# A change to a kernel

A Trainium2 kernel in raw Bass. Each change is traced through the code before it is run; then its result is given, and at the end why.

## The inputs

From the reference program:

~~~python
D_MODEL = 1024
BATCH = 1
SEQ = 256
DEPTH = 2
D_MIX = D_MODEL
CONV_W = D_MIX // 4
CONV_K = 31
POOL_W = D_MIX // 4
POOL_WINDOWS = (2, 4, 8, 16)
POOL_G = 4
POOL_GW = POOL_W // POOL_G
HEAD_DIM = 64
ATTN_W = D_MIX // 2
N_HEADS = ATTN_W // HEAD_DIM
IDX_HEADS = 4
IDX_DIM = 64
TOPK_MAX = 256
Q_BLOCK = 128
ROPE_THETA = 10000.0
PLE_DIM = 256
EPS = 1e-6
SPLITS = (CONV_W, CONV_W, CONV_W,
          POOL_W, POOL_W,
          ATTN_W, ATTN_W, ATTN_W, ATTN_W,
          IDX_HEADS * IDX_DIM, IDX_DIM, IDX_HEADS)
D_IN = 3 * CONV_W + 2 * POOL_W + 4 * ATTN_W + IDX_HEADS * IDX_DIM + IDX_DIM + IDX_HEADS
CTX_LEN = 256
GRID_W = 64
NEG_INF = -1e30
GLA_HEADS = 6
GLA_DK = 32
GLA_DV = 64
GLA_LOWRANK = 16
GLA_TAU = 16.0
GLA_CHUNK = 16
ROPE_BASE = 10000.0
SC_WIDTH = 256
SC_GROUPS = 4
NA_HEADS = 6
NA_DH = 64
NA_WIN_ROWS = 8
NA_WIN_COLS = 16
FFN_DIM = 2816
GLA_QK = GLA_HEADS * GLA_DK
GLA_V = GLA_HEADS * GLA_DV
NA_W = NA_HEADS * NA_DH
_drawn_inputs = setup_inputs
def setup_inputs(seed=0):
    out = dict(first_inputs(seed))
    for name, value in second_inputs(seed + 1).items():
        if name != "x":
            out[name + "_2"] = value
    return out
def setup_inputs(seed=0):
    import zlib
    import numpy as np
    out = dict(_drawn_inputs(seed))
    spreads = {}
    factors = {'conv_dw_b': 4.73,
     'conv_ln_b': 8.0,
     'conv_pw_b': 5.814,
     'pool_b': 6.271,
     'gla_wg2_fw_2': 2.916,
     'gla_bg_fw_2': 8.0,
     'gla_wg2_bw_2': 2.872,
     'gla_bg_bw_2': 8.0,
     'gla_norm_g_2': 6.386,
     'sc_conv_b_2': 8.0,
     'na_rpb_2': 64.0,
     'ffn_conv_b_2': 7.119,
     'norm_ffn_g_2': 2.962}
    for name, (base, spread) in spreads.items():
        noise = np.random.default_rng([zlib.crc32(name.encode()), seed]).standard_normal(out[name].shape)
        drawn = base * np.exp(spread * noise) if base else spread * noise
        out[name] = __import__('jax').numpy.asarray(drawn.astype(out[name].dtype))
    for name, factor in factors.items():
        out[name] = (out[name] * factor).astype(out[name].dtype)
    return out
~~~

## The kernel

This version passes the check below. Parts that the changes do not touch are left out, as marked.

~~~python
from contextlib import ExitStack
import numpy as np
import concourse.bass as bass
from concourse import mybir
F32 = mybir.dt.float32
F32R = mybir.dt.float32r
ALU = mybir.AluOpType
ACT = mybir.ActivationFunctionType
AX_X = mybir.AxisListType.X
P = 128
T = 256
TC = 512
TT = T // P
NTOK = TC // P
D = 1024
KS = D // P
DEPTH = 2
UNIT = 1024
EPS = 1e-6
# ... lines 20 to 36 left out
CTX_SUMS_AT = 6
# ... lines 38 to 49 left out
FT = FFN // P
# ... lines 51 to 91 left out
def stream():
    widths, native, beside = [], [], []
    def add(ws, unsplit=False):
# ... lines 95 to 135 left out
def layout(names):
    out, at = {}, 0
    for name, n in names:
# ... lines 139 to 145 stand in the diff
def build(nc, ws, prm, crep, cc, c1, c2, xt, ptin, mat1, wgp, nab, out):
    with ExitStack() as ctx:
        sems = {}
        def S(name):
            if name not in sems:
                sems[name] = ctx.enter_context(nc.semaphore(name))
            return sems[name]
        def sb(stack, name, shape, dt=F32):
            return stack.enter_context(nc.sbuf_tensor(name, shape, dt))
        X = sb(ctx, "X", [P, KS, TC])
# ... lines 156 to 160 left out
        CST = sb(ctx, "CST", [P, NCC])
        PRM = sb(ctx, "PRM", [P, NPC])
        MOD = sb(ctx, "MOD", [P, DEPTH, 48, 2])
        GM = sb(ctx, "GM", [P, KS, 2])
# ... lines 165 to 170 stand in the diff
            return CST[:, a:a + n]
# ... lines 172 to 201 left out
        MS1 = sb(st, "MS1", [P, 4, T])
# ... lines 203 to 220 left out
        GS = sb(mix, "GS", [P, 4, 24])
# ... lines 222 to 245 left out
        TB2 = sb(st, "TB2", [P, KS, TC])
# ... lines 247 to 255 left out
        bank = [ctx.enter_context(nc.psum_tensor(f"bank{i}", [P, 512], F32)) for i in range(8)]
# ... lines 257 to 310 left out
            def nth(self, name, k=1):
                self.seen[name] = self.seen.get(name, 0) + k
                return self.seen[name]
# ... lines 314 to 321 left out
        def ends_pair(it, uc=False):
# ... lines 323 to 416 left out
        def _(pe):
# ... lines 418 to 446 left out
                                           cst("sel")[:, 0:2 * tiles], start=True, stop=True)
# ... lines 448 to 527 left out
            def first_values():
# ... lines 529 to 547 left out
                units = {}
# ... lines 549 to 564 left out
            def half_sums(c, sq):
                b, last = 4 + c, sq.shape[1] - 1
                if b in held:
                    pe.wait_ge(*held[b])
                if c == 0:
# ... lines 570 to 576 stand in the diff
                                               start=(k == 0 and t == 0), stop=(k == last and t == TT - 1))
                ins.then_inc(S("ms_ready"), 1)
                read_by(b, "ms_eps")
            def half_spread(c):
                b = 4 + c
                pe.wait_ge(S("r_tok"), me.nth("r_tok"))
# ... lines 583 to 586 left out
                ins.then_inc(S("r_spread"), 1)
                if c == 1:
                    held[4] = held[5] = (S("t_ready"), me.nth("t_ready", 2 * KS))
            def last_tile_by_halves(slabs, rhs, sq, spread_at):
                units, b0 = [], me.next_tile()
# ... lines 592 to 614 left out
            def pair_by_halves():
# ... lines 616 to 621 left out
                for i, (s, c) in enumerate(HALF_ORDER):
# ... lines 623 to 626 left out
                    given = ("l_split", "x_split")[c]
# ... lines 628 to 638 left out
            def values_by_halves():
                def part(u, c, done, between=None):
                    hi, lo = units[u]
                    given = ("l_split", "x_split")[c]
# ... lines 643 to 660 left out
                units = {}
# ... lines 662 to 681 left out
            def stats_behind(m, n, sq):
                if m < KS - 1:
                    return
# ... lines 685 to 696 stand in the diff
                ins.then_inc(S("ms_ready"), 1)
                read_by(4, "ms_eps")
            def attention(items, score, p, pt_bank, out, uc=False, between=None):
# ... lines 700 to 722 left out
                                ins = nc.tensor.transpose(bank[b][:, c0 + k * P:c0 + (k + 1) * P], p[:, j % 3, e, k * P:(k + 1) * P], cst("ident"))
# ... lines 724 to 761 left out
            def spread_scales(given, done, n=TT):
                pe.wait_ge(S(given), me.nth(given))
                pe.wait_ge(*held[4])
                for t in range(n):
                    ins = nc.tensor.transpose(bank[4][:, t * P:(t + 1) * P], GR[:, 3, t:t + 1].broadcast_to([P, P]), cst("ident"))
                ins.then_inc(S(done), 1)
# ... lines 768 to 883 left out
                        ins = nc.tensor.matmul(bank[b][:, 0:T], cst("ones256"), src[:, k, :], start=(k == 0), stop=(k == 1))
# ... lines 885 to 965 left out
            for l in range(DEPTH):
# ... lines 967 to 1031 left out
                            ins = nc.tensor.transpose(bank[b][:, k * P:(k + 1) * P], KX[:, j, k * P:(k + 1) * P], cst("ident"))
# ... lines 1033 to 1119 left out
                            ins = nc.tensor.matmul(bank[4][:, 6 * i + 2 * k:6 * i + 2 * k + 2], OM[:, k, i * P:(i + 1) * P], cst("blk2"),
                                                   start=True, stop=True)
# ... lines 1122 to 1210 left out
                for m in range(KS):
# ... lines 1212 to 1219 stand in the diff
                for m in range(KS - 1 if uc else KS):
                    fm(FT, n, lambda s: (HHI[:, s, 0:n], HLO[:, s, 0:n]), "wo_freed", "hid_split" if m == 0 else None)
                if uc:
# ... lines 1223 to 1227 left out
        def _(act):
            me = Side(act, "act")
            split = 0
            def A(out, in_, func=ACT.Copy, **kw):
                return nc.scalar.activation(out, in_, func, **kw)
# ... lines 1233 to 1243 left out
            def rest(n=1):
                for _ in range(n):
                    me.u += 1
                    split_to(me.u + AHEAD)
# ... lines 1248 to 1255 left out
            def shift_hi(l, n, shift, rests=()):
                for s in range(KS):
                    if s in rests:
                        rest()
                    for c in range(n // T):
                        w = slice(c * T, (c + 1) * T)
                        act.wait_ge(S("t_ready"), me.nth("t_ready"))
                        A(NHI[:, s, w], TB2[:, s, w], ACT.Identity, bias=MOD[:, l, shift + s, c:c + 1]).then_inc(S("xh_ready"), 1)
            def copy_rows(b, tiles=1):
# ... lines 1265 to 1267 left out
                    act.wait_ge(S("cols_ready"), me.nth("cols_ready"))
# ... lines 1269 to 1282 stand in the diff
                    if i == sq_at:
                        act.wait_ge(S("wo_freed"), me.nth("wo_freed"))
                        A(sq[:, sq.shape[1] - 1, T:TC], X[:, KS - 1, T:TC], ACT.Square).then_inc(S("sq_ready"), 1)
                    if i in rests:
                        rest()
# ... lines 1288 to 1294 stand in the diff
            def residual(n, units, sq, halves=False):
                ring = sq.shape[1]
                for m in range(KS + 2):
                    if halves and m == KS + 1:
# ... lines 1299 to 1311 stand in the diff
                            act.wait_ge(S("sq_used"), 2 * summed[0] + (m - 4) // 2)
                        k = min(KS, ring) - 2 + m - KS
                        A(sq[:, k, 0:n], X[:, m - 2, 0:n], ACT.Square).then_inc(S("sq_ready"), 1)
                summed[0] += 1
                me.tile += KS
            def unscaled_hi(l, s):
                A(NHI[:, s, 0:T], X[:, s, 0:T], ACT.Identity, scale=prm_col(f"norm{l}", s)).then_inc(S("xh_ready"), 1)
            def split_hi(n, src, o, given, slabs=range(KS), first=0):
                for s in slabs:
                    act.wait_ge(S(given), me.nth(given))
# ... lines 1322 to 1351 left out
            for l in range(DEPTH):
                if l == 0:
                    for k in range(KS // 2):
# ... lines 1355 to 1357 left out
# ... lines 1358 to 1364 stand in the diff
                for s in range(KS):
                    if s in (2, 5, 7):
                        rest()
# ... lines 1368 to 1371 left out
                    if s == 0:
                        act.wait_ge(S("r_spread"), l + 1)
                        A(MS1[:, 3, :], bank[4][:, 0:T]).then_inc(S("r_copied"), 1)
                    act.wait_ge(S("t_ready"), me.nth("t_ready"))
                    A(NHI[:, s, T:TC], Y1[:, s, :]).then_inc(S("xh_ready"), 1)
                act.wait_ge(S("r_tok"), me.nth("r_tok"))
# ... lines 1378 to 1399 left out
                def beside(t):
                    if t == 2:
                        for qt in range(TT):
                            act.wait_ge(S("wi_ready"), me.nth("wi_ready"))
                            A(WI[:, qt, :], bank[6 + qt][:, 64:64 + IDXH]).then_inc(S("wi_freed"), 1)
                    if l > 0 and t == 0:
                        act.wait_ge(S("ld_ctx"), 16)
                    if l > 0 and 1 <= t <= 4:
                        A(PL[:, 2 * t - 2:2 * t, :], X[:, 2 * t - 2:2 * t, T:TC], ACT.Square).then_inc(S("csq_ready"), 1)
# ... lines 1409 to 1418 left out
                for t in range(UNDIVIDED):
# ... lines 1420 to 1422 left out
                    A(Z[:, t, :], Z[:, t, :], ACT.Identity, bias=prm_col(f"bin{l}", t)).then_inc(S("z_freed"), 1)
                    beside(t)
                for t in range(UNDIVIDED, NZ1):
# ... lines 1426 to 1430 left out
                    A(Z[:, t, :], bank[t % 4 if t < ATTEND_FROM - 1 else t % 2][:, 0:T], ACT.Identity,
                      bias=prm_col(f"bin{l}", t)).then_inc(S("z_freed"), 1)
# ... lines 1433 to 1435 left out
                    if t == ROW_GROUP_AT - 1:
# ... lines 1437 to 1443 stand in the diff
# ... lines 1444 to 1477 left out
                    if t == 23:
                        act.wait_ge(S("pv_done"), 8 * l + 8)
                        out(1)
                        silu("cgate", 0, 2)
                me.seen["pv_done"] = 8 * (l + 1)
                silu("pgate", 2, 2)
                guess(MS1[:, 0, :], MS1[:, 2, :], "cvar_eps")
                def ple(u, tiles):
                    for j in tiles:
                        if j < 3:
# ... lines 1488 to 1516 left out
                for m in range(KS + 2):
# ... lines 1518 to 1527 left out
                    if l > 0 and m < KS:
# ... lines 1529 to 1535 stand in the diff
            me.seen["z_freed"] = NZ1 * DEPTH
            for l in range(DEPTH):
                uc = l < DEPTH - 1
                n = TC if uc else T
                seqs = 2 if uc else 1
# ... lines 1541 to 1658 left out
                for k in range(3):
                    act.wait_ge(S("gpv_done"), me.nth("gpv_done"))
# ... lines 1661 to 1667 stand in the diff
                            A(NHI[:, 3 + k, 0:n], ZB[:, Z2["scx"] + k, 0:n]).then_inc(S("xh_ready"), 1)
# ... lines 1669 to 1679 left out
                softmax(items2(uc), L2, PT2, ST2, 1.0, done2, False, end_of_gated)
# ... lines 1681 to 1687 stand in the diff
                    if p < FT:
                        for w in range(2):
# ... lines 1690 to 1693 left out
                            A(CF[:, w, p % 3, 0:n], bank[me.next_tile()][:, 0:n], ACT.Identity,
                              bias=prm_col(f"fb{l}", j), scale=prm_col(f"fw{l}", 2 * FT + j)).then_inc(S("centre_ready"), 1)
# ... lines 1696 to 1701 left out
                    if p >= 2:
                        act.wait_ge(S("hid_ready"), me.nth("hid_ready"))
# ... lines 1704 to 1710 stand in the diff
            V = nc.vector
# ... lines 1712 to 1722 left out
            def rest(n=1):
                for _ in range(n):
                    me.u += 1
                    split_to(me.u + AHEAD)
            def unit(n=1):
                rest(n)
# ... lines 1729 to 1743 stand in the diff
                at = min(2 * (m - 5), sq.shape[1] - 2)
                dve.wait_ge(S("sq_ready"), me.nth("sq_ready", 2 if m == KS - 2 else 1))
                if m == KS - 1:
                    dve.wait_ge(S("sq_used"), me.nth("sq_used"))
# ... lines 1748 to 1758 stand in the diff
                V.tensor_scalar(GR[:, 0, 0:nt], bank[4][:, 0:nt], EPS, None, ALU.add).then_inc(S("ms_eps"), 1)
                rsqrt(*(GR[:, i, 0:nt] for i in (0, 2, 1, 3)), "r_tok")
                dve.wait_ge(S("r_spread"), me.nth("r_spread"))
            def gather_squares(k):
                dve.wait_ge(S("sq_ready"), me.nth("sq_ready", 2 if k == 1 else 1))
                V.tensor_tensor(Y1[:, 0:2, :], Y1[:, 0:2, :], Y1[:, 2 * k:2 * k + 2, :], ALU.add).then_inc(S("sq_sum"), 1)
                dve.wait_ge(S("sq_sum"), me.nth("sq_sum"))
            def divide(l, t):
                dve.wait_ge(S("unit_done"), (4 + NZ1 + 2 + 2 * KS) * l + 4 + t + 1)
                V.tensor_tensor(Z[:, t, :], bank[t][:, 0:T], MS1[:, 3, :], ALU.mult).then_inc(S("zr_ready"), 1)
# ... lines 1769 to 1772 left out
            def split_lo(n, src, o, done, slabs=range(KS)):
                for s in slabs:
                    dve.wait_ge(S("xh_ready"), me.nth("xh_ready"))
                    V.tensor_tensor(NLO[:, s, o:o + n], src[:, s, 0:n], NHI[:, s, o:o + n].bitcast(F32), ALU.subtract).then_inc(S(done), 1)
# ... lines 1777 to 1833 left out
            for l in range(DEPTH):
                if l == 0:
                    dve.wait_ge(S("ld_gain"), 16)
                    for k in range(KS // 2):
# ... lines 1838 to 1840 left out
                        if k > 0:
                            gather_squares(k)
                rest(2 if l == 0 else 1)
                dve.wait_ge(S("ms_ready"), me.nth("ms_ready"))
                V.tensor_scalar(GR[:, 0, 0:TT], bank[4][:, 0:TT], EPS, None, ALU.add).then_inc(S("ms_eps"), 1)
                rsqrt(*(GR[:, i, 0:TT] for i in (0, 2, 1, 3)), "r_tok")
                if l > 0:
                    rest()
                for s in range(KS + 1):
                    if s in (2, 5, 7):
                        rest()
                    if s == 0:
                        dve.wait_ge(S("r_copied"), l + 1)
                    if s < KS:
                        V.scalar_tensor_tensor(Y1[:, s, :], X[:, s, 0:T], prm_col(f"norm{l}", s), MS1[:, 3, :],
                                               ALU.mult, ALU.mult).then_inc(S("t_ready"), 1)
# ... lines 1857 to 1897 left out
                        V.tensor_tensor(sc, sc, causal, ALU.add).then_inc(S("dve_chain"), 1)
# ... lines 1899 to 1905 left out
                        V.tensor_scalar(MB[:, qt, 0:nk], sc, -2.0e38, -1.0e30, ALU.is_gt, ALU.mult).then_inc(S("dve_chain"), 1)
                        dve.wait_ge(S("dve_chain"), me.nth("dve_chain"))
                        V.tensor_tensor(MB[:, qt, 0:nk], MB[:, qt, 0:nk], causal, ALU.add).then_inc(S("dve_chain"), 1)
# ... lines 1909 to 1951 left out
                for t in range(NZ1):
# ... lines 1953 to 1966 left out
                    if l > 0 and t == CTX_SUMS_AT - 1:
                        dve.wait_ge(S("csq_ready"), KS // 2)
                        for n in (4, 2):
                            V.tensor_tensor(PL[:, 0:n, :], PL[:, 0:n, :], PL[:, n:2 * n, :], ALU.add).then_inc(S("csq_sum"), 1)
                            dve.wait_ge(S("csq_sum"), me.nth("csq_sum"))
                    if l > 0 and t == CTX_SUMS_AT + 1:
                        dve.wait_ge(S("csum_ready"), 1)
                        V.tensor_scalar(GR[:, 0, 0:TT], bank[4][:, 0:TT], EPS, None, ALU.add).then_inc(S("csum_eps"), 1)
                    if l > 0 and t == CTX_SUMS_AT + 2:
                        rsqrt(*(GR[:, i, 0:TT] for i in (0, 2, 1, 3)), "rc_tok")
                    if t == 7:
                        dve.wait_ge(S("glu_ready"), l + 1)
                        dve.wait_ge(S("z_freed"), zb + Z1["val"] + 2)
# ... lines 1980 to 2011 left out
                def lows(src, slabs, first):
                    for m in slabs:
                        dve.wait_ge(S("xh_ready"), me.nth("xh_ready"))
                        V.tensor_tensor(NLO[:, first + m, 0:T], src[:, m, :], NHI[:, first + m, 0:T].bitcast(F32),
                                        ALU.subtract).then_inc(S("y_split"), 1)
                split_to(me.u + 1 + AHEAD)
                dve.wait_ge(S("cstat_ready"), me.nth("cstat_ready"))
                V.tensor_scalar(MS1[:, 0, :], bank[5][:, 0:T], EPS, None, ALU.add).then_inc(S("cvar_eps"), 1)
                rsqrt(MS1[:, 0, :], MS1[:, 2, :], MS1[:, 1, :], MS1[:, 3, :])
                V.tensor_tensor(CV[:], CV[:], bc(MS1[:, 3, :], 2), ALU.mult).then_inc(S("cn_ready"), 1)
                rest(2)
                lows(OB, range(4), 4)
# ... lines 2024 to 2031 left out
                if l > 0:
# ... lines 2033 to 2035 left out
                    V.tensor_tensor(GF[:], GM[:, :, 0], prm_col("fin1", 0, KS), ALU.mult).then_inc(S("gf_made"), 1)
# ... lines 2037 to 2053 left out
                for m in range(KS):
                    rest()
                    dve.wait_ge(S("gate_freed"), me.nth("gate_freed"))
                    V.tensor_tensor(PL[:, m, :], PL[:, m, :], SG[:, m % 2, :], ALU.mult).then_inc(S("dve_chain"), 1)
                    dve.wait_ge(S("dve_chain"), me.nth("dve_chain"))
                    V.tensor_tensor(X[:, m, 0:T], X[:, m, 0:T], PL[:, m, :], ALU.add).then_inc(S("x_new"), 1)
# ... lines 2060 to 2070 left out
                    unscaled_lo(1, KS - 1)
                else:
                    me.nth("sq_ready", KS // 2)
            rest()
            dve.wait_ge(S("ms_ready"), me.nth("ms_ready"))
            sums = bank[4][:, 0:2 * TT].rearrange("p (t k) -> p t k", k=2)
            V.tensor_scalar(GR[:, 0, TT:], sums[:, :, 0], EPS, None, ALU.add).then_inc(S("dve_chain"), 1)
            dve.wait_ge(S("dve_chain"), me.nth("dve_chain"))
            V.scalar_tensor_tensor(GR[:, 0, 0:TT], GR[:, 0, TT:], EPS, sums[:, :, 1], ALU.mult, ALU.add).then_inc(S("ms_eps"), 1)
            rsqrt(*(GR[:, i, :] for i in (0, 2, 1, 3)), "r_tok")
            me.seen["r_spread"] = DEPTH + 1
            dve.wait_ge(S("r_spread"), DEPTH + 1)
            me.seen["t_ready"] = KS * DEPTH
            for s in range(KS + 1):
                if s == 6:
                    rest()
                if s < KS:
                    V.scalar_tensor_tensor(TB2[:, s, 0:T], X[:, s, 0:T], GF[:, s:s + 1], bank[4][:, 0:T],
                                           ALU.mult, ALU.mult).then_inc(S("t_ready"), 1)
                if s >= 1:
                    dve.wait_ge(S("xh_ready"), me.nth("xh_ready"))
                    dve.wait_ge(S("t_ready"), me.nth("t_ready"))
# ... lines 2093 to 2097 left out
            def modulate(l, n, gain, shift, scale, rests=()):
                seqs = n // T
                V.scalar_tensor_tensor(GM[:, :, 0:seqs], MOD[:, l, scale:scale + KS, 0:seqs], 1.0, bl(prm_col(gain, 0, KS), seqs),
                                       ALU.add, ALU.mult).then_inc(S("dve_chain"), 1)
                dve.wait_ge(S("dve_chain"), me.nth("dve_chain"))
# ... lines 2103 to 2109 stand in the diff
                    dve.wait_ge(S("xh_ready"), me.nth("xh_ready"))
                    dve.wait_ge(S("t_ready"), me.nth("t_ready"))
                    return V.scalar_tensor_tensor(NLO[:, s, w], TB2[:, s, w], MOD[:, l, shift + s, c:c + 1],
                                                  NHI[:, s, w].bitcast(F32), ALU.add, ALU.subtract)
                for s in range(KS + 1):
# ... lines 2115 to 2118 left out
                    if s >= 1:
                        for c in range(seqs):
# ... lines 2121 to 2126 stand in the diff
                V.scalar_tensor_tensor(X[:, KS - 1, T:TC], bank[6][:, 0:T], MOD[:, l, gate + KS - 1, 1:2], X[:, KS - 1, T:TC],
                                       ALU.mult, ALU.add).then_inc(S("wo_freed"), 1)
            tile_end = [0]
            def modulate_by_halves(l, gain, shift, scale, before, beside_hidden, residual_at, root_at, rests, split_at=None):
                V.scalar_tensor_tensor(GM[:], MOD[:, l, scale:scale + KS, :], 1.0, bl(prm_col(gain, 0, KS), 2),
                                       ALU.add, ALU.mult).then_inc(S("dve_chain"), 1)
                dve.wait_ge(S("dve_chain"), me.nth("dve_chain"))
                me.nth("sq_ready")
                def root(c, beside=None):
                    g = slice(TT * c, TT * (c + 1))
                    dve.wait_ge(S("ms_ready"), me.nth("ms_ready"))
                    V.tensor_scalar(GR[:, 0, g], bank[4 + c][:, 0:TT], EPS, None, ALU.add).then_inc(S("ms_eps"), 1)
                    rsqrt(*(GR[:, i, g] for i in (0, 2, 1, 3)), "r_tok", beside)
                def scaled(i):
                    s, c = HALF_ORDER[i]
                    V.scalar_tensor_tensor(scaled_half(s, c, beside_hidden), X[:, s, c * T:(c + 1) * T], GM[:, s, c:c + 1],
                                           bank[4 + c][:, 0:T], ALU.mult, ALU.mult).then_inc(S("t_ready"), 1)
                def low(i):
# ... lines 2145 to 2147 left out
                    dve.wait_ge(S("t_ready"), me.nth("t_ready"))
# ... lines 2149 to 2161 left out
                for i in range(2 * KS + 1):
# ... lines 2163 to 2172 left out
                    if i == KS - 2:
                        low(i - 1)
                        dve.wait_ge(S("r_spread"), me.nth("r_spread"))
# ... lines 2176 to 2180 left out
                    if i >= 1:
# ... lines 2182 to 2190 stand in the diff
                                               ALU.mult, ALU.add).then_inc(S("wo_lat"), 1)
                        continue
# ... lines 2193 to 2199 stand in the diff
                        w = slice(c * T, (c + 1) * T)
                        ins = V.scalar_tensor_tensor(X[:, m, w], b[:, w], MOD[:, l, gate + m, c:c + 1], X[:, m, w],
# ... lines 2202 to 2206 left out
            for l in range(DEPTH):
                uc = l < DEPTH - 1
                n = TC if uc else T
                seqs = 2 if uc else 1
                nt = 2 * seqs
# ... lines 2212 to 2227 left out
                    V.tensor_tensor(a, a, x, ALU.mult).then_inc(S("dve_chain"), 1)
                    dve.wait_ge(S("dve_chain"), me.nth("dve_chain"))
                    w = [prm_col(f"scw{l}", 2 * tap + k) for tap in range(3)]
                    V.tensor_scalar(x, a, w[1], prm_col(f"scbias{l}", k), ALU.mult, ALU.add).then_inc(S("dve_chain"), 1)
                    dve.wait_ge(S("dve_chain"), me.nth("dve_chain"))
                    a, y = seq(a, n), seq(x, n)
                    V.scalar_tensor_tensor(y[:, :, 1:], a[:, :, :-1], w[0], y[:, :, 1:], ALU.mult, ALU.add).then_inc(S("dve_chain"), 1)
                    dve.wait_ge(S("dve_chain"), me.nth("dve_chain"))
                    V.scalar_tensor_tensor(y[:, :, :-1], a[:, :, 1:], w[2], y[:, :, :-1], ALU.mult, ALU.add).then_inc(S("dve_chain"), 1)
# ... lines 2237 to 2313 left out
                def masks(i):
# ... lines 2315 to 2325 left out
                    last = across(bank[4][:], 4)
                    V.tensor_tensor(across(two, 2), last[:, :, 0:2, :], mask("maskf", 2), ALU.mult)
                    V.tensor_tensor(across(OM[:, 2, 0:T], 2), last[:, :, 2:4, :], mask("maskb", 2), ALU.mult).then_inc(S("am_read"), 1)
# ... lines 2329 to 2332 left out
                def output(k):
                    z = ZB[:, Z2["r"] + k, 0:n]
                    dve.wait_ge(S("osq_ready"), me.nth("osq_ready"))
                    V.scalar_tensor_tensor(z, bank[O_BANK[k]][:, 0:n], prm_col(f"glag{l}"), z,
                                           ALU.mult, ALU.mult).then_inc(S("og_read"), 1)
                def output_eps():
                    dve.wait_ge(S("oms_ready"), me.nth("oms_ready"))
                    V.tensor_scalar(GS[:, 0, 0:6 * nt], bank[4][:, 0:6 * nt], EPS, None, ALU.add).then_inc(S("oms_eps"), 1)
                def output_norm(k):
                    z = ZB[:, Z2["r"] + k, 0:n]
                    dve.wait_ge(S("osc_ready"), me.nth("osc_ready"))
                    V.tensor_tensor(z, z, bank[O_BANK[k]][:, 0:n], ALU.mult).then_inc(S("yo_ready"), 1)
# ... lines 2345 to 2397 left out
                for i in range(nt):
                    masks(i)
                for k in range(3):
                    output(k)
                def end_of_gated(i):
                    if i == 0:
                        output_eps()
                    if i == 1:
                        rsqrt(*(GS[:, j, 0:6 * nt] for j in (0, 2, 1, 3)), "ors_ready")
                    if i == 2:
                        for k in range(3):
                            output_norm(k)
# ... lines 2410 to 2514 left out
def constants():
    f = np.float32
    cc, c1, c2 = np.zeros((P, NCC), f), np.zeros((P, NC1), f), np.zeros((P, NC2), f)
    def put(arr, table, name, value):
        a, n = table[name]
        arr[:, a:a + n] = value
# ... lines 2521 to 2556 left out
    put(c2, C2, "maskf", i[:, None] <= i[None, :])
    put(c2, C2, "maskb", i[:, None] >= i[None, :])
    v = np.arange(T)
# ... lines 2560 to 2565 stand in the diff
    t = np.arange(T)
# ... lines 2567 to 2572 left out
def kernel(**inp):
# ... lines 2574 to 2579 left out
    def put(units):
        nonlocal at
        for u in units:
            assert u.shape[1] == WIDTHS[at]
            ws[W_AT[at], :, 0:u.shape[1]] = u
            at += 1
# ... lines 2586 to 2659 left out
    cc, c1, c2 = constants()
# ... lines 2661 to 2668 left out
~~~

## The check

Each version is built for the chip and then run in the instruction-level simulator with its race detector on. The run must end, and the outputs must be finite and agree with the reference within bounds. A version can fail by a data race, a semaphore race, a deadlock, NaN or inf, wrong values, a read of memory that it has not written, or a refusal by the build. The simulator fills memory that was never written with NaN and refuses most reads of bytes that still belong to an earlier tile.

## Change 1, to the kernel above

~~~diff
--- before.py
+++ after.py
@@ -139,7 +139,7 @@
         out[name] = (at, n)
         at += n
     return out, at
-CC, NCC = layout([("ident", P), ("ones", P), ("ones256", P), ("blk", P), ("glrone", 1), ("sel", 10), ("qsc", 1), ("blk2", 2)])
+CC, NCC = layout([("ident", P), ("ones", P), ("ones256", P), ("blk", P), ("glrone", 1), ("sel", 10), ("qsc", 1), ("blk2", 2), ("eps", 1)])
 C1, NC1 = layout([("perm", P), ("cos", T), ("sin", T), ("causal", 2 * T), ("win0", 4 * T), ("win1", 4 * P)])
 C2, NC2 = layout([("perm", P), ("cos", T), ("sin", T), ("uf", T), ("ub", T), ("maskf", P), ("maskb", P),
                   ("bd4", T), ("bd2", P)])
@@ -165,6 +165,7 @@
         CV2 = sb(ctx, "CV2", [P, KS, 40])
         ROWS = sb(ctx, "ROWS", [P, 512])
         GR = sb(ctx, "GR", [P, 4, 2 * TT])
+        UNREAD = sb(ctx, "UNREAD", [P, 1])
         PICK = sb(ctx, "PICK", [P, 2 * NTOK - 1])
         def cst(name):
             a, n = CC[name]
@@ -570,7 +571,7 @@
                     pe.wait_ge(S("sq_gathered"), me.nth("sq_gathered"))
                     me.nth("sq_ready", KS // 2)
                 pe.wait_ge(S("sq_ready"), me.nth("sq_ready"))
-                for k in (0, last):
+                for k in (0, last - 1, last):
                     for t in range(TT):
                         ins = nc.tensor.matmul(bank[b][:, 0:TT], sq[:, k, c * T + t * P:c * T + (t + 1) * P],
                                                PICK[:, NTOK - 1 - t:NTOK - 1 - t + TT],
@@ -685,12 +686,11 @@
                 if 4 in held:
                     pe.wait_ge(*held[4])
                 nt, last = n // P, sq.shape[1] - 1
-                for k in (0, last):
+                for k in (0, last - 1, last):
                     if k == 0:
                         pe.wait_ge(S("sq_gathered"), me.nth("sq_gathered"))
                     else:
-                        me.nth("sq_ready", KS // 2)
-                        pe.wait_ge(S("sq_ready"), me.nth("sq_ready"))
+                        pe.wait_ge(S("sq_ready"), me.nth("sq_ready", 1 if k == last else KS // 2))
                     for t in range(nt):
                         ins = nc.tensor.matmul(bank[4][:, 0:nt], sq[:, k, t * P:(t + 1) * P], PICK[:, NTOK - 1 - t:NTOK - 1 - t + nt],
                                                start=(k == 0 and t == 0), stop=(k == last and t == nt - 1))
@@ -1212,8 +1212,13 @@
                     if m > 0:
                         fm(KS, n, rhs, "wo_freed")
                     stats_behind(m, n, SQ2)
-                spread_scales("r_tok", "r_spread", n // P)
-                held[4] = (S("t_ready"), me.nth("t_ready", KS * seqs))
+                spread_scales("r_tok", "r_spread")
+                if uc:
+                    pe.wait_ge(*held[5])
+                    for t in range(TT):
+                        ins = nc.tensor.transpose(bank[5][:, t * P:(t + 1) * P], GR[:, 3, TT + t:TT + t + 1].broadcast_to([P, P]), cst("ident"))
+                    ins.then_inc(S("r_spread"), 1)
+                held[4] = held[5] = (S("t_ready"), me.nth("t_ready", KS * seqs))
                 fm_side_by_side(AHEAD, n, rhs, "up_freed", "x_split")
                 for m in range(AHEAD, 2 * FT):
                     fm(KS, n, rhs, "up_freed")
@@ -1269,14 +1274,16 @@
                 made_rows[0] += 1
                 A(ROWS[:], bank[b][:]).then_inc(S("rows_copied"), 1)
             made_rows = [0]
-            def guess(m, g, given):
+            def guess(m, g, given, bias=0.0):
                 act.wait_ge(S(given), me.nth(given))
-                A(g, m, ACT.Abs_reciprocal_sqrt).then_inc(S("rs_guess"), 1)
+                A(g, m, ACT.Abs_reciprocal_sqrt, bias=bias).then_inc(S("rs_guess"), 1)
+            def load_root_table():
+                A(UNREAD[:], cst("eps"), ACT.Abs_reciprocal_sqrt)
             def squares(n, sq, s, k):
                 A(sq[:, k:k + 2, 0:n], X[:, s:s + 2, 0:n], ACT.Square).then_inc(S("sq_ready"), 1)
             summed = [0]
             def shift_by_halves(l, shift, beside_hidden, sq, sq_at, root_at, rests, split_at=None):
-                guess(GR[:, 0, 0:TT], GR[:, 2, 0:TT], "ms_eps")
+                guess(bank[4][:, 0:TT], GR[:, 2, 0:TT], "ms_ready", cst("eps"))
                 if -1 in rests:
                     rest()
                 for i, (s, c) in enumerate(HALF_ORDER):
@@ -1288,7 +1295,7 @@
                     if i == split_at:
                         split_to(me.u + 1 + AHEAD)
                     if i == root_at:
-                        guess(GR[:, 0, TT:], GR[:, 2, TT:], "ms_eps")
+                        guess(bank[5][:, 0:TT], GR[:, 2, TT:], "ms_ready", cst("eps"))
                     act.wait_ge(S("t_ready"), me.nth("t_ready"))
                     A(NHI[:, s, c * T:(c + 1) * T], scaled_half(s, c, beside_hidden), ACT.Identity,
                       bias=MOD[:, l, shift + s, c:c + 1]).then_inc(S("xh_ready"), 1)
@@ -1299,13 +1306,15 @@
                         act.wait_ge(S("wo_lat"), me.nth("wo_lat"))
                         A(sq[:, ring - 1, 0:T], X[:, KS - 1, 0:T], ACT.Square).then_inc(S("sq_ready"), 1)
                         continue
-                    if m < KS:
-                        rest(1 if halves and m == KS - 1 else units)
                     if m >= 3 and m % 2 == 1 and m < KS:
                         act.wait_ge(S("wo_freed"), me.nth("wo_freed", 2))
                         if m - 3 >= ring:
                             act.wait_ge(S("sq_used"), 2 * summed[0] + (m - 5) // 2)
                         squares(n, sq, m - 3, min(m - 3, ring - 2))
+                    if m < KS:
+                        rest(1 if halves and m == KS - 1 else units)
+                    if m == KS:
+                        load_root_table()
                     if m >= KS:
                         act.wait_ge(S("wo_freed"), me.nth("wo_freed"))
                         if m == KS and m - 2 >= ring:
@@ -1358,7 +1367,9 @@
                         squares(T, Y1, 2 * k, 2 * k)
                         split_to((1, 1, 2, 2)[k])
                 rest(2 if l == 0 else 1)
-                guess(GR[:, 0, 0:TT], GR[:, 2, 0:TT], "ms_eps")
+                if l == 0:
+                    act.wait_ge(S("ld_cst"), 16)
+                guess(bank[4][:, 0:TT], GR[:, 2, 0:TT], "ms_ready", cst("eps"))
                 if l > 0:
                     rest()
                 zb = NZ1 * l
@@ -1437,7 +1448,7 @@
                         copy_rows(5, 2)
                     beside(t)
                     if l > 0 and t == CTX_SUMS_AT + 1:
-                        guess(GR[:, 0, 0:TT], GR[:, 2, 0:TT], "csum_eps")
+                        guess(bank[4][:, 0:TT], GR[:, 2, 0:TT], "csum_ready", cst("eps"))
                     if t == 3:
                         act.wait_ge(S("ki_roped"), l + 1)
                         A(Z[64:P, Z1["kiwi"], :], Z[0:64, Z1["kiwi"], :]).then_inc(S("ki_ready"), 1)
@@ -1529,7 +1540,10 @@
                         act.wait_ge(S("tc_ready"), m + 1)
                         A(NHI[:, m, T:TC], TBC[:, m, :], ACT.Identity, bias=MOD[:, 0, SH1 + m, 1:2]).then_inc(S("xh_ready"), 1)
             rest()
+            load_root_table()
+            me.seen["ms_eps"] = DEPTH
             guess(GR[:, 0, :], GR[:, 2, :], "ms_eps")
+            me.nth("ms_ready")
             act.wait_ge(S("x_split"), me.nth("x_split", KS * DEPTH))
             act.wait_ge(S("y_split"), me.nth("y_split", KS * DEPTH))
             act.wait_ge(S("pw_freed"), 2 * DEPTH)
@@ -1661,7 +1675,7 @@
                     A(OM[:, k, 0:n], bank[O_BANK[k]][:, 0:n], ACT.Square).then_inc(S("osq_ready"), 1)
                 def end_of_gated(i):
                     if i == 0:
-                        guess(GS[:, 0, 0:12 * seqs], GS[:, 2, 0:12 * seqs], "oms_eps")
+                        guess(bank[4][:, 0:12 * seqs], GS[:, 2, 0:12 * seqs], "oms_ready", cst("eps"))
                     if i == 1:
                         act.wait_ge(S("sc_ready"), me.nth("sc_ready", 2))
                         for k in range(2):
@@ -1681,7 +1695,7 @@
                 act.wait_ge(S("y_split"), me.nth("y_split", KS))
                 me.from_bank_3()
                 residual(n, 1, SQ2)
-                guess(GR[:, 0, 0:n // P], GR[:, 2, 0:n // P], "ms_eps")
+                guess(bank[4][:, 0:n // P], GR[:, 2, 0:n // P], "ms_ready", cst("eps"))
                 shift_hi(l, n, SH2)
                 act.wait_ge(S("x_split"), me.nth("x_split", KS))
                 for p in range(FT + 2):
@@ -1704,7 +1718,7 @@
                         A(HHI[:, p - 2, 0:n], CF[:, 1, (p - 2) % 3, 0:n]).then_inc(S("hh_ready"), 1)
                 act.wait_ge(S("hid_split"), me.nth("hid_split", 3))
                 residual(n, 3, SQF, uc)
-            guess(GR[:, 0, 0:TT], GR[:, 2, 0:TT], "ms_eps")
+            guess(bank[4][:, 0:TT], GR[:, 2, 0:TT], "ms_ready", cst("eps"))
         @block.vector
         def _(dve):
             me = Side(dve, "dve")
@@ -1729,15 +1743,16 @@
                 dve.wait_ge(S("unit_done"), me.u)
             def rsqrt(m, g, t, out, done="dve_chain", beside=None):
                 dve.wait_ge(S("rs_guess"), me.nth("rs_guess"))
-                for o, last in ((g, "dve_chain"), (out, done)):
-                    V.scalar_tensor_tensor(t, m, -0.5, g, ALU.mult, ALU.mult).then_inc(S("dve_chain"), 1)
-                    if beside is not None:
-                        beside(o is out)
-                    dve.wait_ge(S("dve_chain"), me.nth("dve_chain"))
-                    V.tensor_tensor(t, t, g, ALU.mult).then_inc(S("dve_chain"), 1)
-                    dve.wait_ge(S("dve_chain"), me.nth("dve_chain"))
-                    V.scalar_tensor_tensor(o, t, 1.5, g, ALU.add, ALU.mult).then_inc(S(last), 1)
-                    dve.wait_ge(S(last), me.nth(last))
+                V.scalar_tensor_tensor(t, m, -0.5, g, ALU.mult, ALU.mult).then_inc(S("dve_chain"), 1)
+                if beside is not None:
+                    beside(0)
+                dve.wait_ge(S("dve_chain"), me.nth("dve_chain"))
+                V.tensor_tensor(t, t, g, ALU.mult).then_inc(S("dve_chain"), 1)
+                if beside is not None:
+                    beside(1)
+                dve.wait_ge(S("dve_chain"), me.nth("dve_chain"))
+                V.scalar_tensor_tensor(out, t, 1.5, g, ALU.add, ALU.mult).then_inc(S(done), 1)
+                dve.wait_ge(S(done), me.nth(done))
             def add_squares(m, n, sq):
                 if m < KS - 2:
                     return
@@ -1748,11 +1763,8 @@
                 V.tensor_tensor(sq[:, 0:2, 0:n], sq[:, 0:2, 0:n], sq[:, at:at + 2, 0:n], ALU.add).then_inc(S("sq_used"), 1)
                 if m == KS - 1:
                     dve.wait_ge(S("sq_used"), me.nth("sq_used"))
-                    V.tensor_tensor(sq[:, 0, 0:n], sq[:, 0, 0:n], sq[:, 1, 0:n], ALU.add).then_inc(S("dve_chain"), 1)
-                    dve.wait_ge(S("dve_chain"), me.nth("dve_chain"))
-                    dve.wait_ge(S("sq_ready"), me.nth("sq_ready"))
-                    V.tensor_tensor(sq[:, 0, 0:n], sq[:, 0, 0:n], sq[:, sq.shape[1] - 2, 0:n], ALU.add).then_inc(S("sq_gathered"), 1)
-                    me.nth("sq_ready")
+                    V.tensor_tensor(sq[:, 0, 0:n], sq[:, 0, 0:n], sq[:, 1, 0:n], ALU.add).then_inc(S("sq_gathered"), 1)
+                    me.nth("sq_ready", 2)
             def stats(n):
                 nt = n // P
                 dve.wait_ge(S("ms_ready"), me.nth("ms_ready"))
@@ -2103,7 +2115,7 @@
                 stats(n)
                 def scaled(s, c):
                     w = slice(c * T, (c + 1) * T)
-                    V.scalar_tensor_tensor(TB2[:, s, w], X[:, s, w], GM[:, s, c:c + 1], bank[4][:, w],
+                    V.scalar_tensor_tensor(TB2[:, s, w], X[:, s, w], GM[:, s, c:c + 1], bank[4 + c][:, 0:T],
                                            ALU.mult, ALU.mult).then_inc(S("t_ready"), 1)
                 def low(s, c):
                     w = slice(c * T, (c + 1) * T)
@@ -2121,6 +2133,8 @@
                             ins = low(s - 1, c)
                         ins.then_inc(S("x_split"), 1)
                     if s < KS and seqs == 2:
+                        if s == 0:
+                            dve.wait_ge(S("r_spread"), me.nth("r_spread"))
                         scaled(s, 1)
             def last_residual(l, gate):
                 dve.wait_ge(S("unit_done"), tile_end[0])
@@ -2182,9 +2196,9 @@
                         low(i - 1)
             def residual(l, n, gate, units, sq, dots=(), halves=False):
                 for m in range(KS):
+                    add_squares(m, n, sq)
                     if halves and m == KS - 1:
                         rest()
-                        add_squares(m, n, sq)
                         tile_end[0] = me.u + units - 1
                         dve.wait_ge(S("lat_made"), me.nth("lat_made"))
                         V.scalar_tensor_tensor(X[:, m, 0:T], bank[me.next_tile()][:, 0:T], MOD[:, l, gate + m, 0:1], X[:, m, 0:T],
@@ -2193,7 +2207,6 @@
                     rest(units)
                     for _ in range(dots[m] if dots else 0):
                         dot()
-                    add_squares(m, n, sq)
                     dve.wait_ge(S("unit_done"), me.u)
                     b = bank[me.next_tile()]
                     for c in range(n // T):
@@ -2560,6 +2573,7 @@
     put(c2, C2, "bd4", i[:, None] // GDK == v[None, :] // GDV)
     put(c2, C2, "bd2", i[:, None] // GDK % 2 == i[None, :] // GDV)
     put(cc, CC, "qsc", np.where(i < 64, GDK ** -0.5, 1.0)[:, None])
+    put(cc, CC, "eps", EPS)
     put(cc, CC, "blk2", (i[:, None] // GDV == np.arange(2)[None, :]) / float(GDV))
     return cc, c1, c2
 def bias_index():
~~~

### Trace

1. Hunks in order.
- `CC` gains a last entry `("eps", 1)`, so `CST` grows by one column; `put(cc, CC, "eps", EPS)` fills it.
- `UNREAD` is a new [P, 1] SBUF tensor.
- `half_sums` and `stats_behind` sum three slabs, `(0, last - 1, last)`, into banks 4 and 5; `sq_ready` counting is rewritten.
- PE second-half spread: bank 5 now takes the second sequence's scales; there are two `r_spread` increments, and `held[4]`, `held[5]` change.
- `guess` takes a bias; `load_root_table` writes `UNREAD`.
- Most `guess` calls read bank 4 or 5 on `ms_ready`, `csum_ready` or `oms_ready`, not `GR`/`GS` on `ms_eps`, `csum_eps` or `oms_eps`.
- ACT `residual`: `squares` moves before `rest`; a table load comes at m == KS.
- `ld_cst` wait on ACT at l == 0.
- End of first half: `seen["ms_eps"] = DEPTH`, and one `ms_ready` is counted off.
- DVE `rsqrt`: one Newton pass instead of two.
- DVE `add_squares`: one add fewer, and called earlier in `residual`.
- DVE `modulate` reads `bank[4 + c]` and waits on a second `r_spread`.

2. The `eps` operand. `bias=cst("eps")` is a [P, 1] SBUF operand for an ACTIVATE, which is legal: ScalarE takes scale or bias as a per-partition pointer. The bytes come from `put(cc, CC, "eps", EPS)`, and ACT waits `ld_cst` at 16 before its first `guess`. The load itself is left out. For an input m the seed is 1/sqrt(m + EPS), the same quantity as before.

3. The sums. Take ring 8, so last = 7. ACT makes slabs 0-1 at m=3, 2-3 at m=5, 4-5 at m=7, then slab 6 at m=8 and slab 7 at m=9: five `sq_ready` increments. DVE `add_squares` at m=6 counts 2 and adds slabs 2-3; at m=7 it counts 3, adds 4-5, waits `sq_used`, then folds slab 1 into 0 with `sq_gathered`; `nth("sq_ready", 2)` brings it to 5. PE waits `sq_gathered`, then `sq_ready` at +4 for k=6 and +5 for k=7. Every slab is summed once. In `half_sums` c=0 counts 4 and then waits for the fifth, which ACT issues after slab last - 1, and c=1 waits for the sixth. Values agree.

4. Does moving `add_squares` before `rest` lock up? At m=7 DVE waits for ACT's third `squares`, which waits `wo_freed` at +6. DVE has already issued m=0 to 6 by then. ACT's move asks nothing later than that, so there is no cycle.

5. Bank 5 in the second half. PE increments `r_spread` after bank 4 and again after bank 5. DVE waits once in `stats(n)` and once at s == 0 before `scaled(s, 1)`. Each half reads `bank[4 + c][:, 0:T]`, matching the 2 x 128 columns transposed. `held[5]` must exist at `pe.wait_ge(*held[5])`; its first setting is in lines left out.

6. Can PE overwrite bank 4 while ACT still reads it for `guess`? `read_by(4, "ms_eps")` covers only DVE's read. The next spread waits `r_tok`, though; `r_tok` follows `rs_guess`, which ACT posts when its read completes. For the `ms_ready` paths that chain closes the question.

7. `ms_ready` counts on ACT: first half l=0 gives 1, l=1 gives 2, and the final one is skipped by `me.nth("ms_ready")`. The final `guess` waits `ms_eps` at 3: l=0, l=1, and the last `scalar_tensor_tensor`. These agree.

8. Now the link the old wait supplied. Before, DVE issued `V.tensor_scalar(GR[:, 0, 0:TT], bank[4][:, 0:TT], EPS, None, ALU.add).then_inc(S("ms_eps"), 1)`, ACT waited `ms_eps` and posted `rs_guess`, and DVE waited `rs_guess`. Thus `rs_guess` proved that the `GR[:, 0]` write had completed. Now ACT waits `ms_ready`, which PE posts. At l=0: PE raises `ms_ready` to 1; DVE and ACT both pass. ACT reads bank 4, writes `GR[:, 2]` and posts `rs_guess` = 1. DVE issues the `tensor_scalar`, then in `rsqrt` passes `dve.wait_ge(S("rs_guess"), 1)` and issues `V.scalar_tensor_tensor(t, m, -0.5, g, ...)` with m = `GR[:, 0, 0:TT]`.

9. Is there any other DVE wait between the write of `GR[:, 0]` and its read? In the l=0 path the lines are adjacent: `tensor_scalar`, then `rsqrt(...)`, whose only wait first is `rs_guess`. DVE never waits on `ms_eps`. The same holds in `stats(n)` and in `root(c)`. No DVE instruction stands in between. The vector-engine page of the Trainium skill says the DRAIN does not make a same-engine read after write safe, with no semaphore between two consecutive ops. The kernel itself puts such waits in, as with `sq_used` before the fold in `add_squares`. The write of `GR[:, 0]` and the read of m are therefore unordered: a read-after-write race, first met at the opening statistics of l=0 and present on every schedule, because no semaphore joins them.

10. A second unordered pair sits in the same place. On `ms_ready`, ACT reads `bank[4][:, 0:TT]` and DVE reads `bank[4][:, 0:TT]`, with nothing ordering one before the other. The PSUM page of the Trainium skill counts a ScalarE read against a VectorE read of one bank and quadrant as a collision. In `root(c)` the same applies to banks 4 and 5, and with `oms_ready` to bank 4. Before the change ACT read SBUF here, after DVE's PSUM read had completed.

11. Remaining places. The final first-half `guess` still waits `ms_eps`, and `cvar_eps` still guards `MS1`, so those two `rsqrt` calls stay ordered. In `rsqrt`, t keeps its `dve_chain` waits and the output its wait on `done`; `beside` is called with 0 and 1, as with False and True before. `UNREAD` is written repeatedly by ACT alone and never read. One Newton step from a table seed is a question of accuracy that the printed lines do not settle, and it comes after the race.

12. Weighing. Counts, sums and waits between engines hold up, and no deadlock or unwritten read appears in the printed lines. What was lost is DVE's own completion wait on `ms_eps`, which used to arrive through ACT. The forecast is a data race reported on `GR[:, 0]` between DVE's `tensor_scalar` and the first `scalar_tensor_tensor` of `rsqrt` at l=0, with the unordered ACT and DVE reads of bank 4 as a further conflict of the same class. Some chance remains that the detector orders same-engine accesses and ignores read against read.

Verdict before the run: it fails with a data race (chance of passing: 14 in 100).

### Result

The version failed with a data race.

~~~text
PsumBankConflict: PSUM bank conflict (core 0): Activation READ(bank4) and the earlier DVE READ(bank4) both use PSUM bank 4, partitions 0-31, and nothing orders them: the earlier instruction is DVE instruction #21 and engine Activation is only synchronized with DVE instructions through #18.
Prior Instruction I-12317 : DVE TensorScalarPtr wait:S[ms_ready]>=1 out=[dt.float32@GR_set:[[16, 128], [1, 2]]] in=[dt.float32@bank4_set:[[512, 128], [1, 2]], 0.000001] op0=AluOpType.add reverse0=False op1=AluOpType.bypass reverse1=False apply_transpose=False is_tensor_scalar_addr=False is_scalar_tensor_tensor=False is_tensor_tensor_scan=False negate_second_output=False  update:S[ms_eps]++1
Current Instruction I-9831 : ACT Activation wait:S[ms_ready]>=1 out=[dt.float32@GR_set+8:[[16, 128], [1, 2]]] in=[dt.float32@bank4_set:[[512, 128], [1, 2]], dt.float32@CST_set+526:[[527, 128], [1, 1]], 1, 0] func=ActivationFunctionType.Abs_reciprocal_sqrt  update:S[rs_guess]++1
~~~

## Trying a fix

Step 10 found it: ACT I-9831 and DVE I-12317 both read bank 4 behind `ms_ready`>=1, unordered. Waiting `ms_eps` orders both reads and closes step 9's `GR` race. `csum` and `oms` guesses return to SBUF, since PE may reuse bank 4 after their `_eps` counts.

~~~diff
--- before.py
+++ after.py
@@ -1284,5 +1284,5 @@
             summed = [0]
             def shift_by_halves(l, shift, beside_hidden, sq, sq_at, root_at, rests, split_at=None):
-                guess(bank[4][:, 0:TT], GR[:, 2, 0:TT], "ms_ready", cst("eps"))
+                guess(bank[4][:, 0:TT], GR[:, 2, 0:TT], "ms_eps", cst("eps"))
                 if -1 in rests:
                     rest()
@@ -1296,5 +1296,5 @@
                         split_to(me.u + 1 + AHEAD)
                     if i == root_at:
-                        guess(bank[5][:, 0:TT], GR[:, 2, TT:], "ms_ready", cst("eps"))
+                        guess(bank[5][:, 0:TT], GR[:, 2, TT:], "ms_eps", cst("eps"))
                     act.wait_ge(S("t_ready"), me.nth("t_ready"))
                     A(NHI[:, s, c * T:(c + 1) * T], scaled_half(s, c, beside_hidden), ACT.Identity,
@@ -1370,5 +1370,5 @@
                 if l == 0:
                     act.wait_ge(S("ld_cst"), 16)
-                guess(bank[4][:, 0:TT], GR[:, 2, 0:TT], "ms_ready", cst("eps"))
+                guess(bank[4][:, 0:TT], GR[:, 2, 0:TT], "ms_eps", cst("eps"))
                 if l > 0:
                     rest()
@@ -1449,5 +1449,5 @@
                     beside(t)
                     if l > 0 and t == CTX_SUMS_AT + 1:
-                        guess(bank[4][:, 0:TT], GR[:, 2, 0:TT], "csum_ready", cst("eps"))
+                        guess(GR[:, 0, 0:TT], GR[:, 2, 0:TT], "csum_eps")
                     if t == 3:
                         act.wait_ge(S("ki_roped"), l + 1)
@@ -1676,5 +1676,5 @@
                 def end_of_gated(i):
                     if i == 0:
-                        guess(bank[4][:, 0:12 * seqs], GS[:, 2, 0:12 * seqs], "oms_ready", cst("eps"))
+                        guess(GS[:, 0, 0:12 * seqs], GS[:, 2, 0:12 * seqs], "oms_eps")
                     if i == 1:
                         act.wait_ge(S("sc_ready"), me.nth("sc_ready", 2))
@@ -1696,5 +1696,5 @@
                 me.from_bank_3()
                 residual(n, 1, SQ2)
-                guess(bank[4][:, 0:n // P], GR[:, 2, 0:n // P], "ms_ready", cst("eps"))
+                guess(bank[4][:, 0:n // P], GR[:, 2, 0:n // P], "ms_eps", cst("eps"))
                 shift_hi(l, n, SH2)
                 act.wait_ge(S("x_split"), me.nth("x_split", KS))
@@ -1719,5 +1719,5 @@
                 act.wait_ge(S("hid_split"), me.nth("hid_split", 3))
                 residual(n, 3, SQF, uc)
-            guess(bank[4][:, 0:TT], GR[:, 2, 0:TT], "ms_ready", cst("eps"))
+            guess(bank[4][:, 0:TT], GR[:, 2, 0:TT], "ms_eps", cst("eps"))
         @block.vector
         def _(dve):
~~~

DVE's read and its `GR` write now end before ACT's guess, and `rs_guess` carries that back to DVE. PE's scale spreads wait `r_tok`, which follows ACT's read. The waits match the passing version, so the counts should hold. The risks are a left-out PE write to bank 4 before `r_tok`, the single Newton step's accuracy, and a hidden fault in the moved squares or the bank 5 spread. A pass is likelier than not. Chance of passing: 77 in 100.

The patched version passed the check.

The run confirms the `ms_eps` order, though not on a chip. The patch cures the fault and gives up ACT's guess beside DVE's read, plus the bank reads at `csum` and `oms`. That "PE may reuse bank 4" there guesses at left-out lines, and no run tested those two hunks alone. "The waits match the passing version" is true of the guesses only: the second `r_spread` wait is new. ACT's `me.nth("ms_ready")` now serves no wait.

## Why change 1 failed

The rule is the PSUM page's: a ScalarE read and a VectorE read of one bank and quadrant must be ordered. In the original passing kernel ACT read `GR` in SBUF after `ms_eps`, which DVE's read of the bank had posted.

Results on a chip can be wrong when the reads overlap: the PSUM page reports `PSUM_COLLISION` and wrong data for this pairing. This kernel was not run on a chip.

The trace in hindsight. Step 10 decided it, but only as "a second unordered pair". Step 12 says that the "waits between engines hold up", which is false: nothing orders ACT's read of bank 4 against DVE's, as step 10 shows. Step 12 also ranked the cause wrongly: its forecast of a race reported on `GR[:, 0]` is false, since the report is on bank 4. The `GR[:, 0]` write and read without a wait is supported by the vector-engine page, but the message neither confirms nor refutes it. The patched version orders both pairs, the second through `ms_eps` and `rs_guess`. Step 12's doubt that the detector "ignores read against read" is settled: it does not. Step 3's ring of 8 was assumed, since the shape is left out.

To carry over. When an operand of one engine moves from an SBUF copy to the PSUM bank itself, check whether another engine reads or writes the same bank and quadrant with nothing ordering the two accesses: reads against reads conflict too. Check also which completion wait went with the old semaphore.
